# A change to a kernel

A Trainium2 kernel in Tile for eight cores. Each change is traced through the code before it is run; then its result is given, and at the end why.

## The inputs

From the reference program:

~~~python
D_MODEL = 1024
BATCH = 1
SEQ = 1024
DEPTH = 2
A_HEADS = 8
A_HEAD_DIM = 64
A_WIDTH = A_HEADS * A_HEAD_DIM
A_KV_RANK = 128
IDX_HEADS = 8
IDX_DIM = 64
TOPK_MAX = 256
Q_BLOCK = 128
POOL_WINDOWS = (2, 4, 8, 16)
POOL_WIDTH = D_MODEL - A_WIDTH
POOL_GROUP = POOL_WIDTH // len(POOL_WINDOWS)
EVEN_SPLITS = (A_WIDTH, A_WIDTH + A_KV_RANK, A_WIDTH + A_KV_RANK + IDX_HEADS * IDX_DIM, A_WIDTH + A_KV_RANK + IDX_HEADS * IDX_DIM + IDX_DIM, A_WIDTH + A_KV_RANK + IDX_HEADS * IDX_DIM + IDX_DIM + IDX_HEADS)
EVEN_IN = EVEN_SPLITS[-1] + POOL_WIDTH
C_HEADS = 8
C_HEAD_DIM = 128
C_WIDTH = C_HEADS * C_HEAD_DIM
CONV_WIDTH = 4
CHUNK = 64
ODD_SPLITS = (3 * C_WIDTH, 4 * C_WIDTH, 4 * C_WIDTH + C_HEADS)
ODD_IN = 4 * C_WIDTH + 2 * C_HEADS
D_FF = 4 * D_MODEL
N_EVEN = (DEPTH + 1) // 2
N_ODD = DEPTH // 2
ROPE_THETA = 10000.0
NORM_EPS = 1e-6
NEG_SCORE = -1e30
kernel_name = 'hybrid_dsa_pool_gdn_trunk'
~~~

The reference program's inputs, by name, type and shape, before any split over the cores:

~~~text
x: bfloat16 [1, 1024, 1024]
mix_norm: bfloat16 [2, 1024]
mlp_norm: bfloat16 [2, 1024]
w_ff1: bfloat16 [2, 1024, 4096]
w_ff2: bfloat16 [2, 4096, 1024]
ev_w_in: bfloat16 [1, 1024, 1736]
ev_kv_norm: bfloat16 [1, 128]
ev_w_uk: bfloat16 [1, 128, 64]
ev_w_uv: bfloat16 [1, 128, 64]
ev_pool_w: bfloat16 [1, 4, 128, 128]
ev_pool_scale: bfloat16 [1, 512]
ev_w_out: bfloat16 [1, 1024, 1024]
od_w_in: bfloat16 [1, 1024, 4112]
od_conv_w: bfloat16 [1, 4, 3072]
od_a_log: bfloat16 [1, 8]
od_dt_bias: bfloat16 [1, 8]
od_o_norm: bfloat16 [1, 128]
od_w_out: bfloat16 [1, 1024, 1024]
final_norm: bfloat16 [1024]
~~~

## The kernel

This version passes the check below. Parts that the changes do not touch are left out, as marked.

~~~python
from statistics import NormalDist
import numpy as np
import ml_dtypes
import concourse.bass as bass
from concourse import mybir
BF = mybir.dt.bfloat16
F = mybir.dt.float32
A = mybir.AluOpType
AF = mybir.ActivationFunctionType
X = mybir.AxisListType.X
ALL8 = [list(range(8))]
BIG = 1.0e30
PAD = 2.0 ** 102
NITER = 11
RING = 9
PIECES = ((0, 1), (2, 3), (4, 5), (6,), (7,))
PIECE = {b: (q, i) for q, p in enumerate(PIECES) for i, b in enumerate(p)}
def input_shard_spec():
    return {}
def _tables():
    pos = np.arange(1024)
    inv = (10000.0 ** (-np.arange(0, 64, 2, dtype=np.float32) / 64)).astype(np.float32)
# ... lines 23 to 57 left out
def kernel(tc, ins, outs):
    nc = tc.nc
    V, S, G, T, D = nc.vector, nc.scalar, nc.gpsimd, nc.tensor, nc.sync
# ... lines 61 to 67 left out
    def after(inst, dep):
        tc.add_manual_dep(inst.ins, dep.ins.name, mybir.DependencyInfo(mybir.DependencyClass.Sync, mybir.DependencyReason.DATA), reason="gate")
    def bc(ap, n):
        return ap.unsqueeze(2).broadcast_to([ap.shape[0], ap.shape[1], n])
    def mid(ap, n):
        return ap.unsqueeze(1).broadcast_to([ap.shape[0], n, ap.shape[1]])
    def blk(ap):
        return ap.rearrange("p (k t) -> p k t", t=128)
    def gather(dst, src):
        with tc.collective(replica_groups=ALL8, shared_outs=[dst], sems=1) as cc:
            (recv,) = cc.sems
            cc.remote_dma_broadcast_einops(dst, src, remote_sem=recv, repeat="R p f -> S p R f")
            cc.wait_inc(recv, 16, acquire=[dst])
    order = tc.manual_schedule(engines={mybir.EngineType.Activation, mybir.EngineType.Pool})
    with order, tc.sbuf_pool(name="cst", bufs=1) as cst, tc.sbuf_pool(name="ring", bufs=1) as ring, tc.psum_pool(name="ps", bufs=1) as ps:
        def pA(name):
            return ps.tile([128, 1024], F, name=name, tag="A", bufs=2)
        def pB(name, dt=F):
            return ps.tile([128, 512], F, name=name, tag="B", bufs=4) if dt is F else ps.tile([128, 1024], BF, name=name, tag="B", bufs=4)
        gate = [None]
        def wchunk(name, dmas):
            t = ring.tile([128, 4096], BF, name=name, tag="w", bufs=RING)
            for o, i in dmas(t[:]):
                d = D.dma_start(out=o, in_=i)
                if gate[0] is not None:
                    after(d, gate[0])
                    gate[0] = None
            return t[:]
        def full(src):
            return lambda t: [(t.rearrange("p (k c) -> p k c", k=4), src.rearrange("(k p) c -> p k c", p=128))]
        def cols(src):
            return lambda t: [(t.rearrange("p (k c) -> p k c", k=8), src.rearrange("(k p) c -> p k c", p=128))]
        def quart(src):
            return lambda t: [(t.rearrange("p (k c) -> p k c", k=16), src.rearrange("(k p) c -> p k c", p=128))]
        def table(name):
            S.preload_act_table_set(name)
        LNEXP, SILU, EXPT = "natural_log_exp_and_others", "silu_and_others", "exp_and_others"
        table(LNEXP)
        epst = cst.tile([128, 1], F, name="epst")
        V.memset(epst[:], 1e-6)
        def rpow(out, in_, p, scale=1.0):
            S.activation(out=out, in_=in_, func=AF.Ln, bias=epst[0:out.shape[0], :], scale=scale)
            S.activation(out=out, in_=out, func=AF.Exp, scale=p)
        hT = cst.tile([128, 8, 128], F, name="hT")
        tab = cst.tile([128, 96], F, name="tab")
        cb = cst.tile([128, 12, 128], BF, name="cb")
        cf = cst.tile([128, 128], F, name="cf")
        st = cst.tile([128, NITER + 1], F, name="st")
        rows = cst.tile([64, 128], BF, name="rows")
        g0 = cst.tile([128, 16], F, name="g0")
        vecs = cst.tile([128, 64], F, name="vecs")
        crow = cst.tile([12, 128], BF, name="crow")
        cvw = cst.tile([128, 12], F, name="cvw")
        hg = cst.tile([128, 8, 128], BF, name="hg")
        wh = cst.tile([128, 8, 3, 128], BF, name="wh")
        wba = cst.tile([128, 8, 2], BF, name="wba")
        hs2 = cst.tile([128, 2], BF, name="hs2")
        ident = cb[:, 0, :]
# ... lines 126 to 128 left out
        def load_w1(l, a=0, b=8):
            return [wchunk("w1_%d_%d" % (l, c), cols(ins["w_ff1"][l, :, c * 512:(c + 1) * 512])) for c in range(a, b)]
        def load_w2(l):
            return [wchunk("w2_%d_%d" % (l, c), quart(ins["w_ff2"][l, (c % 2) * 2048:(c % 2 + 1) * 2048, (c // 2) * 256:(c // 2 + 1) * 256])) for c in range(8)]
        def pH(name):
            return [pB(name + "0"), pB(name + "1")]
        def reg(hp, co):
            return hp[co % 2][:, (co // 2) * 128:(co // 2 + 1) * 128]
        def wout(hp, yT, wo, ks, first, last, co):
            for j, k in enumerate(ks):
                T.matmul(reg(hp, co), lhsT=wo[k // 4][:, (k % 4) * 1024 + co * 128:(k % 4) * 1024 + (co + 1) * 128], rhs=yT[:, k, :], start=(first and j == 0), stop=(last and j == len(ks) - 1), skip_group_check=True)
        def evac_h(hp, co, l):
            if l == 0:
                V.tensor_copy(out=hT[:, co, :], in_=reg(hp, co))
            else:
                V.tensor_tensor(out=hT[:, co, :], in0=reg(hp, co), in1=hT[:, co, :], op=A.add)
            S.activation(out=hg[:, co, :], in_=hT[:, co, :], func=AF.Copy, scale=vecs[:, 16 + 8 * l + co:17 + 8 * l + co])
        def ff1(l, w1, pool, mid_step):
            sq = pool.tile([128, 8, 128], BF, name="sq")
            S.activation(out=sq[:], in_=hT[:], func=AF.Square)
            aT = pool.tile([128, 32, 128], BF, name="aT")
            for c in range(8):
# ... lines 151 to 153 left out
                rl = pool.tile([128, 512], F, name="rl", bufs=2)
# ... lines 155 to 159 left out
        def mlp_t(l, w1, w2, pool, done):
            r2 = pool.tile([128, 128], F, name="r2")
            def scale(sq):
                rp = pB("rp")
                for k in range(8):
                    T.matmul(rp[:, 0:128], lhsT=ones, rhs=sq[:, k, :], start=(k == 0), stop=(k == 7))
                V.tensor_scalar(out=r2[:], in0=rp[:, 0:128], scalar1=1.0 / 1024, scalar2=1e-6, op0=A.mult, op1=A.add)
                V.reciprocal(out=r2[:], in_=r2[:])
            aT = ff1(l, w1, pool, scale)
            for co in range(8):
# ... lines 170 to 173 left out
                t = pool.tile([128, 128], F, name="mot", bufs=2)
# ... lines 175 to 177 left out
        with tc.sbuf_pool(name="att", bufs=1) as at:
            x0 = at.tile([128, 1024], BF, name="x0")
            xh = at.tile([16, 1024], BF, name="xh")
            wA = at.tile([128, 8, 200], BF, name="wA")
            wk2 = at.tile([128, 128], BF, name="wk2")
            pt = at.tile([128, 4, 128], BF, name="pt")
            ph = at.tile([16, 4, 128], BF, name="ph")
            pw = at.tile([128, 4, 128], BF, name="pw")
# ... lines 186 to 204 left out
            cmask = at.tile([128, 1040], F, name="cmask", tag="f32t")
            G.iota(cmask[:, 0:1024], pattern=[[1, 1024]], base=0, channel_multiplier=0, allow_small_or_imprecise_dtypes=True)
            G.tensor_scalar(out=cmask[:, 0:1024], in0=cmask[:, 0:1024], scalar1=tab[:, 64:65], scalar2=-BIG, op0=A.is_gt, op1=A.mult)
            warm = at.tile([128, 512], BF, name="warm", tag="pr", bufs=3)
# ... lines 209 to 221 left out
            xg = at.tile([128, 8, 128], F, name="xg", tag="f32s", bufs=3)
            hnT = at.tile([128, 2, 8, 128], BF, name="hnT")
# ... lines 224 to 230 left out
            scr = at.tile([128, 1024], BF, name="scr", tag="pr", bufs=3)
            ss = at.tile([128, 1], F, name="ss")
            rstd = at.tile([128, 1], F, name="rstd")
# ... lines 234 to 242 left out
            kvs = at.tile([128, 200], F, name="kvs")
            V.tensor_scalar(out=kvs[:], in0=pkv[:, 0:200], scalar1=rstd[:], scalar2=None, op0=A.mult)
            wi = kvs[:, 192:200]
            def rope(dst, src, nh, eng, tmp_tag):
                cos = mid(tab[:, 0:32], nh)
                sin = mid(tab[:, 32:64], nh)
                t1 = at.tile([128, nh, 32], F, name="rt1" + tmp_tag)
                t2 = at.tile([128, nh, 32], F, name="rt2" + tmp_tag)
# ... lines 251 to 258 left out
            ev1 = at.tile([128, 8, 128], BF, name="ev1")
            ev2 = at.tile([128, 8, 192], BF, name="ev2")
            gs1 = at.tile([128, 128], BF, name="gs1")
            gs2 = at.tile([128, 192], BF, name="gs2")
            def pack(src, dst, nm):
                kr = at.tile([128, 1, 64], F, name="kr" + nm)
                kd = at.tile([128, 2, 64], BF, name="kd" + nm)
                eng = V if nm == "i" else G
                rope(kr, src, 1, eng, "k" + nm)
                eng.tensor_copy(out=kd[:, 0, :], in_=kr[:, 0, :])
                eng.tensor_tensor(out=kd[:, 1, :], in0=kr[:, 0, :], in1=kd[:, 0, :], op=A.subtract)
                kp = pB("kp" + nm, BF)
                T.transpose(kp[:, 0:128], kd[:].rearrange("p a d -> p (a d)"), ident)
                V.tensor_copy(out=dst, in_=kp[:, 0:128])
            css = at.tile([128, 1], F, name="css")
            crs = at.tile([128, 1], F, name="crs")
            cscr = at.tile([128, 128], BF, name="cscr")
            S.activation(out=cscr[:], in_=kvs[:, 0:128], func=AF.Square, scale=float(128 ** -0.5), accum_out=css[:])
            rpow(crs[:], css[:], -0.5)
            cn = at.tile([128, 128], F, name="cn")
# ... lines 279 to 287 left out
            cT = at.tile([128, 128], F, name="cT")
            cTh = at.tile([128, 2, 128], BF, name="cTh")
# ... lines 290 to 292 left out
            for k in range(8):
                T.matmul(pqi[:, 0:512], lhsT=hnT[:, 1, k, :], rhs=wQI[:, k * 512:(k + 1) * 512], start=False, stop=(k == 7))
                if k == 4:
# ... lines 296 to 298 left out
                    kk = at.tile([128, 128], F, name="kk")
                    V.tensor_copy(out=kk[:], in_=kps[:, 0:128])
            def qk_rope(pp, eng):
                qr = at.tile([128, 8, 64], F, name="qr")
                rope(qr, pp, 8, eng, "q")
                return qr
            def heads_rope(qr, eng):
                hl = at.tile([128, 2, 8, 2, 64], BF, name="hl")
                S.copy(out=hl[:, 0, :, 0, :], in_=qr[:])
                cp = V.tensor_copy if eng is V else S.copy
                cp(out=hl[:, 0, :, 1, :], in_=hl[:, 0, :, 0, :])
                eng.tensor_tensor(out=hl[:, 1, :, 0, :], in0=qr[:], in1=hl[:, 0, :, 0, :], op=A.subtract)
                cp(out=hl[:, 1, :, 1, :], in_=hl[:, 1, :, 0, :])
                return hl
            def heads_T(hl, name, eng):
                qT = at.tile([128, 2, 8, 128], BF, name=name + "T")
                for z in range(2):
                    qps = pB(name + "tp", BF)
                    for hh in range(8):
                        T.transpose(qps[:, hh * 128:(hh + 1) * 128], hl[:, z, hh, :, :].rearrange("p a d -> p (a d)"), ident)
                    if z == 0 or eng is not V:
                        S.copy(out=qT[:, z, :, :].rearrange("p h t -> p (h t)"), in_=qps[:])
                    else:
                        V.tensor_copy(out=qT[:, z, :, :].rearrange("p h t -> p (h t)"), in_=qps[:])
                return qT
            pqs = at.tile([128, 512], F, name="pqs")
# ... lines 325 to 331 left out
            gt = at.tile([128, 1], BF, name="gt")
# ... lines 333 to 350 left out
            acc = at.tile([128, 1024], F, name="acc")
# ... lines 352 to 354 left out
            for hh in range(8):
# ... lines 356 to 359 left out
                rel = at.tile([128, 1024], F, name="rel", tag="f32s", bufs=3)
# ... lines 361 to 377 left out
            s2 = at.tile([128, 1], F, name="s2")
            sqj = at.tile([128, 256], BF, name="sqj")
            S.activation(out=sqj[:], in_=acc[:, 0:256], func=AF.Square, scale=1.0 / 16, accum_out=s2[:])
            s1 = at.tile([128, 1], F, name="s1")
            sig = at.tile([128, 1], F, name="sig")
            V.tensor_reduce(out=s1[:], in_=acc[:, 0:256], axis=X, op=A.add)
            V.tensor_scalar(out=s1[:], in0=s1[:], scalar1=1.0 / 256, scalar2=None, op0=A.mult)
            V.scalar_tensor_tensor(out=sig[:], in0=s1[:], scalar=s1[:], in1=s2[:], op0=A.mult, op1=A.subtract)
            V.tensor_scalar(out=sig[:], in0=sig[:], scalar1=-1.0, scalar2=1e-30, op0=A.mult, op1=A.max)
            S.activation(out=sig[:], in_=sig[:], func=AF.Ln)
            S.activation(out=sig[:], in_=sig[:], func=AF.Exp, scale=0.5)
            for hh in (6, 7):
                V.scalar_tensor_tensor(out=acc[:, 512:1024], in0=rels[hh][:, 512:1024], scalar=wi[:, hh:hh + 1], in1=acc[:, 512:1024], op0=A.mult, op1=A.add)
            S.activation(out=pqs[:], in_=pq[:, 0:512], func=AF.Copy, scale=rstd[:])
            q_r = qk_rope(pqs[:], G)
            yT = at.tile([128, 8, 128], BF, name="yT")
            xtp = pB("xtp", BF)
            for k in range(8):
                T.transpose(xtp[:, k * 16:(k + 1) * 16], xh[:, k * 128:(k + 1) * 128], ident[0:16, 0:16])
            cvp = pB("cvp", BF)
            T.transpose(cvp[:, 0:12], crow[:], ident[0:12, 0:12])
            S.copy(out=cvw[:], in_=cvp[:, 0:12])
            xhT = at.tile([128, 8, 16], BF, name="xhT")
            for k in range(8):
                S.activation(out=xhT[:, k, :], in_=xtp[:, k * 16:(k + 1) * 16], func=AF.Copy, scale=g0[:, k:k + 1])
            scrh = at.tile([16, 1024], BF, name="scrh", tag="pr", bufs=3)
            ssh = at.tile([16, 1], F, name="ssh")
            S.activation(out=scrh[:], in_=xh[:], func=AF.Square, scale=1.0 / 32, accum_out=ssh[:])
            rpow(ssh[:], ssh[:], -0.5)
            pu = pB("pu")
# ... lines 408 to 412 left out
            us = at.tile([128, 512], BF, name="us")
            uh = at.tile([16, 512], BF, name="uh")
            S.activation(out=us[:], in_=pu[:], func=AF.Copy, scale=rstd[:])
            S.activation(out=uh[:], in_=puh[0:16, :], func=AF.Copy, scale=ssh[:])
            pps = pB("pps")
            for g in range(4):
                s_ = slice(g * 128, (g + 1) * 128)
                T.matmul(pps[:, s_], lhsT=us[:, s_], rhs=pt[:, g, :], start=True, stop=False)
                T.matmul(pps[:, s_], lhsT=uh[:, s_], rhs=ph[:, g, :], start=False, stop=True)
            pooled = at.tile([128, 512], BF, name="pooled")
            S.copy(out=pooled[:], in_=pps[:])
            ybp = pB("ybp")
            for g in range(4):
                s_ = slice(g * 128, (g + 1) * 128)
                T.matmul(ybp[:, s_], lhsT=pw[:, g, :], rhs=pooled[:, s_], start=True, stop=True)
            for g in range(4):
                S.activation(out=yT[:, 4 + g, :], in_=ybp[:, g * 128:(g + 1) * 128], func=AF.Copy, scale=vecs[:, 32 + g:33 + g])
            q_hl = heads_rope(q_r, G)
            qT = heads_T(q_hl, "q", G)
            slog = at.tile([128, 8, 1024], F, name="slog")
            for hh in range(8):
                lp = pA("lp")
                for n in range(2):
                    for z in range(2):
                        T.matmul(lp[:, n * 512:(n + 1) * 512], lhsT=qT[:, z, hh, :], rhs=ev2[:, 4 * n:4 * n + 4, 0:128], start=(z == 0), stop=(z == 1))
                S.copy(out=slog[:, hh, :], in_=lp[:])
            hp = pH("hp")
            for co in range(8):
                T.matmul(reg(hp, co), lhsT=x0[:, co * 128:(co + 1) * 128], rhs=ident, start=(co < 2), stop=False, skip_group_check=True)
                wout(hp, yT, wo, (4, 5, 6, 7), False, False, co)
            sm = at.tile([128, 1024], F, name="sm", tag="f32s", bufs=3)
            G.tensor_tensor(out=sm[:], in0=acc[:], in1=cmask[:, 0:1024], op=A.add)
            thr0 = at.tile([128, 1], F, name="thr0")
            V.scalar_tensor_tensor(out=thr0[:], in0=tab[:, 67:68], scalar=sig[:], in1=s1[:], op0=A.mult, op1=A.add)
            stp = at.tile([128, NITER + 1], F, name="stp")
            V.tensor_scalar(out=stp[:], in0=st[:], scalar1=sig[:], scalar2=None, op0=A.mult)
            sb = at.tile([128, 1024], BF, name="sb", tag="pr", bufs=3)
            V.scalar_tensor_tensor(out=sb[:], in0=acc[:], scalar=thr0[:], in1=cmask[:, 0:1024], op0=A.subtract, op1=A.add)
            thr = at.tile([128, 1], F, name="thr")
            V.memset(thr[:], 0.0)
            cnt = at.tile([128, 1], F, name="cnt")
            ge = at.tile([128, 1], F, name="ge")
            junk = at.tile([128, 1024], BF, name="junk", tag="pr", bufs=3)
            for it in range(NITER):
                V.tensor_scalar(out=junk[:], in0=sb[:], scalar1=thr[:], scalar2=0.0, op0=A.is_ge, op1=A.add, accum_out=cnt[:])
                V.tensor_scalar(out=ge[:], in0=cnt[:], scalar1=256.5, scalar2=stp[:, it:it + 1], op0=A.is_ge, op1=A.mult)
                V.scalar_tensor_tensor(out=thr[:], in0=ge[:], scalar=stp[:, it + 1:it + 2], in1=thr[:], op0=A.subtract, op1=A.add)
            V.scalar_tensor_tensor(out=thr[:], in0=stp[:, NITER:NITER + 1], scalar=1.0, in1=thr[:], op0=A.mult, op1=A.add)
            V.tensor_tensor(out=thr[:], in0=thr[:], in1=tab[:, 65:66], op=A.min)
            gsel = at.tile([128, 1040], F, name="gsel", tag="f32t")
            G.memset(gsel[:, 1024:1040], -PAD)
            V.tensor_scalar(out=junk[:], in0=sb[:], scalar1=thr[:], scalar2=0.0, op0=A.is_ge, op1=A.add, accum_out=cnt[:])
            V.scalar_tensor_tensor(out=gsel[:, 0:1024], in0=junk[:], scalar=-2.0 * BIG, in1=sm[:], op0=A.mult, op1=A.add)
            need = at.tile([128, 1], F, name="need")
            i8 = at.tile([128, 8], F, name="i8")
            cap = at.tile([128, 8], F, name="cap")
            G.iota(i8[:], pattern=[[1, 8]], base=0, channel_multiplier=0, allow_small_or_imprecise_dtypes=True)
            G.tensor_scalar(out=need[:], in0=cnt[:], scalar1=-1.0, scalar2=256.0, op0=A.mult, op1=A.add)
            G.tensor_tensor(out=need[:], in0=need[:], in1=tab[:, 66:67], op=A.mult)
            G.tensor_scalar(out=cap[:], in0=i8[:], scalar1=need[:], scalar2=-2.0 * PAD, op0=A.is_ge, op1=A.mult)
            G.tensor_scalar(out=cap[:], in0=cap[:], scalar1=PAD, scalar2=None, op0=A.add)
            m8 = at.tile([128, 8], F, name="m8")
            V.max(out=m8[:], in_=gsel[:, 0:1024])
            V.tensor_tensor(out=m8[:], in0=m8[:], in1=cap[:], op=A.min)
            V.match_replace(out=gsel[:], in_to_replace=m8[:], in_values=gsel[:], imm_value=-2.0 * BIG)
            mb = at.tile([128, 1024], BF, name="mb")
            V.tensor_scalar(out=mb[:], in0=gsel[:, 0:1024], scalar1=-1.5 * BIG, scalar2=-BIG, op0=A.is_gt, op1=A.mult)
            sums = at.tile([128, 9], F, name="sums")
            rs = at.tile([128, 8], F, name="rs")
            def soft(hh):
                ml = slog[:, hh, :]
                mx = at.tile([128, 1], F, name="mx", bufs=8)
                V.tensor_tensor_reduce(out=ml, in0=ml, in1=mb[:], scale=1.0, scalar=-3.0e38, op0=A.add, op1=A.max, accum_out=mx[:])
                return ml, mx
            def soft2(hh, ml, mx):
                nmx = at.tile([128, 1], F, name="nmx", bufs=4)
                G.tensor_scalar(out=nmx[:], in0=mx[:], scalar1=-0.125, scalar2=None, op0=A.mult)
                pr = at.tile([128, 1024], BF, name="pr", tag="pr", bufs=3)
                if hh < 7:
                    S.activation(out=pr[:], in_=ml, func=AF.Exp, scale=0.125, bias=nmx[:], accum_out=sums[:, hh:hh + 1])
                else:
                    for n in range(2):
                        S.activation(out=pr[:, n * 512:(n + 1) * 512], in_=ml[:, n * 512:(n + 1) * 512], func=AF.Exp, scale=0.125, bias=nmx[:], accum_out=sums[:, 7 + n:8 + n])
                    G.tensor_tensor(out=sums[:, 7:8], in0=sums[:, 7:8], in1=sums[:, 8:9], op=A.add)
                return pr
            ptps, pTs, yp, yas, mls, prs = {}, {}, {}, {}, {}, {}
            def s_(h):
                mls[h] = soft(h)
            def e_(h):
                prs[h] = soft2(h, *mls[h])
            def t_(h, n=None):
                ptps[h, n] = ps.tile([128, 1024], BF, name="ptp", tag="A", bufs=2)
                o = 0 if n is None else 4 * n
                for kb in range(8 if n is None else 4):
                    T.transpose(ptps[h, n][:, kb * 128:(kb + 1) * 128], prs[h][:, (o + kb) * 128:(o + kb + 1) * 128], ident)
            def c_(h, eng, n=None):
                if h not in pTs:
                    pTs[h] = at.tile([128, 8, 128], BF, name="pT", bufs=3)
                o, w = (0, 8) if n is None else (4 * n, 4)
                out, in_ = pTs[h][:, o:o + w, :].rearrange("p k t -> p (k t)"), ptps[h, n][:, 0:w * 128]
                if eng is S:
                    S.copy(out=out, in_=in_)
                else:
                    V.tensor_copy(out=out, in_=in_)
            def v_(h, kbs=range(8)):
                if h % 2 == 0 and h // 2 not in yp:
                    yp[h // 2] = pB("yps")
                for kb in kbs:
                    T.matmul(yp[h // 2][:, (h % 2) * 64:(h % 2 + 1) * 64], lhsT=pTs[h][:, kb, :], rhs=ev2[:, kb, 128:192], start=(kb == 0), stop=(kb == 7))
            def y_(j):
                yas[j] = at.tile([128, 2, 64], BF, name="ya", bufs=2)
                V.reciprocal(out=rs[:, 2 * j:2 * j + 2], in_=sums[:, 2 * j:2 * j + 2])
                V.tensor_tensor(out=yas[j][:], in0=yp[j][:, 0:128].rearrange("p (h d) -> p h d", h=2), in1=bc(rs[:, 2 * j:2 * j + 2], 64), op=A.mult)
            def x_(j):
                yas[j, "t"] = pB("ytp", BF)
                T.transpose(yas[j, "t"][:, 0:128], yas[j][:].rearrange("p a d -> p (a d)"), ident)
            def z_(j):
                V.tensor_copy(out=yT[:, j, :], in_=yas[j, "t"][:, 0:128])
            def w_(j):
                for co in range(8):
                    wout(hp, yT, wo, (j,), False, j == 3, co)
                if j == 3:
                    for co in range(8):
                        evac_h(hp, co, 0)
            with tc.sbuf_pool(name="smx", bufs=1), tc.manual_schedule(engines={mybir.EngineType.PE, mybir.EngineType.DVE}):
                s_(0); e_(0); s_(1); e_(1); s_(2); e_(2)
                t_(0); s_(3); c_(0, V); t_(1); c_(1, S); v_(0); t_(2); e_(3)
                s_(4); c_(2, V); v_(1); y_(0); s_(5); e_(4); t_(3); v_(2); x_(0); c_(3, S); z_(0); e_(5)
                s_(6); t_(4); c_(4, V); w_(0); v_(3); t_(5); s_(7); e_(6); c_(5, V); y_(1); t_(6); e_(7); x_(1); c_(6, V); z_(1)
                v_(4); v_(5); y_(2); t_(7, 0); c_(7, V, 0); x_(2); t_(7, 1); c_(7, V, 1); z_(2); w_(1); v_(6); v_(7)
                y_(3); w_(2); x_(3); z_(3); w_(3)
        with tc.sbuf_pool(name="gdn", bufs=1) as gd:
            hs = gd.tile([128, 2], F, name="hs")
            dg = gd.tile([128, 12, 128], BF, name="dg")
            for j in range(12):
                G.tensor_scalar(out=dg[:, j, :], in0=ident, scalar1=cvw[:, j:j + 1], scalar2=None, op0=A.mult)
            zz = [[gd.tile([128, 4, 128], BF, name="zz%d_%d" % (lv, g)) for g in range(2)] for lv in range(6)]
            for lv in range(6):
                for g in range(2):
                    G.tensor_copy(out=zz[lv][g][:], in_=mid(ident, 4))
            evf = [gd.tile([128, 8, 64 * len(p_)], F, name="evh%d" % q) for q, p_ in enumerate(PIECES)]
            snf = [gd.tile([128, 64 * len(p_)], F, name="snd%d" % q) for q, p_ in enumerate(PIECES)]
            evh = [e[:].bitcast(BF) for e in evf]
            snd = [e[:].bitcast(BF) for e in snf]
            rsn = gd.tile([128, 129], F, name="rsn")
            rev = gd.tile([128, 8, 129], F, name="rev")
            rb = rev[:, :, 0:128]
            rc = rev[:, :, 128]
            def hnt(k, r0, r1_):
                q, i = PIECE[k]
                return evh[q][:, r0:r1_, i * 128:(i + 1) * 128]
            def proj_k(ks, ns=(0, 1)):
                for n in ns:
                    for k in ks:
                        T.matmul(kp_[n][:], lhsT=wh[:, k, 1, :], rhs=hnt(k, 4 * n, 4 * n + 4), start=(k == 0), stop=(k == 7))
            with tc.sbuf_pool(name="mlp0", bufs=1) as mp, tc.manual_schedule(engines={mybir.EngineType.PE, mybir.EngineType.DVE}):
                w2a = load_w2(0)
                sqn = mp.tile([128, 8, 128], BF, name="sqn")
# ... lines 571 to 574 left out
                def stat(co):
                    if co == 0:
                        stn.append(pB("stn"))
                    T.matmul(stn[0][:, 0:128], lhsT=ones, rhs=sqn[:, co, :], start=(co == 0), stop=(co == 7), skip_group_check=True)
                    T.matmul(stn[0][:, 128:129], lhsT=sqn[:, co, :], rhs=ones[:, 0:1], start=False, stop=(co == 7), skip_group_check=True)
                def send(dst, src, i):
                    cc[0].remote_dma_broadcast_einops(dst, src, remote_sem=cc[0].sems[i], repeat="R p f -> S p R f")
                def done0(co):
                    q, i = PIECE[co]
                    S.activation(out=snd[q][:, i * 128:(i + 1) * 128], in_=hT[:, co, :], func=AF.Copy, scale=vecs[:, 8 + co:9 + co])
                    V.tensor_tensor(out=sqn[:, co, :], in0=hT[:, co, :], in1=hT[:, co, :], op=A.mult)
                    if not cc:
# ... lines 587 to 604 left out
            gt2 = gd.tile([128, 1], F, name="gt2")
# ... lines 606 to 609 left out
            with tc.sbuf_pool(name="gdn2", bufs=1) as g2, tc.manual_schedule(engines={mybir.EngineType.PE, mybir.EngineType.DVE}):
# ... lines 611 to 613 left out
                xp = [g2.tile([128, 1028], BF, name="xp%d" % c) for c in range(3)]
                for c in range(3):
                    G.memset(xp[c][:, 0:3], 0.0)
                def pj(c, n):
                    return kp_[n][:] if c == 1 else vqp[c][:, n * 512:(n + 1) * 512]
                def proj(c, ks, ns=(0, 1)):
                    for n in ns:
                        for k in ks:
                            T.matmul(pj(c, n), lhsT=wh[:, k, c, :], rhs=hnt(k, 4 * n, 4 * n + 4), start=(k == 0), stop=(k == 7))
                def proj_ba(ks):
                    for k in ks:
                        for n in range(8):
                            T.matmul(bap[:, 2 * n:2 * n + 2], lhsT=hnt(k, n, n + 1).rearrange("p a t -> p (a t)"), rhs=wba[:, k, :], start=(k == 0 and n == 0), stop=(k == 7), skip_group_check=True)
                def evac_p(c, n):
                    V.tensor_tensor(out=blk(xp[c][:, 3 + 512 * n:515 + 512 * n]), in0=blk(pj(c, n)), in1=rb[:, 4 * n:4 * n + 4, :], op=A.mult)
                qsT = g2.tile([128, 1024], BF, name="qsT")
                ksT = [g2.tile([128, 512], BF, name="ksT%d" % g) for g in range(2)]
                vs = g2.tile([128, 1024], BF, name="vs")
                def conv(c, out, n, js=(0, 1, 2, 3)):
                    for j in js:
                        T.matmul(out, lhsT=dg[:, 4 * c + j, :], rhs=xp[c][:, n * 512 + j:n * 512 + j + 512], start=(j == 0), stop=(j == 3))
# ... lines 635 to 640 left out
                ba = g2.tile([128, 2, 8], F, name="ba")
                na = g2.tile([128, 2, 8], F, name="na")
                ax = g2.tile([128, 8], F, name="ax")
# ... lines 644 to 647 left out
                ea = g2.tile([128, 1], F, name="ea")
# ... lines 649 to 653 left out
                gl = g2.tile([128, 8], F, name="gl")
                V.tensor_tensor(out=gl[:], in0=ax[:], in1=na[:, 1, :], op=A.add)
                V.tensor_scalar(out=gl[:], in0=gl[:], scalar1=ea[:], scalar2=-1.0, op0=A.mult, op1=A.mult)
                glh = g2.tile([128, 2, 8], BF, name="glh")
                V.tensor_copy(out=glh[:, 0, :], in_=gl[:])
                V.tensor_tensor(out=glh[:, 1, :], in0=gl[:], in1=glh[:, 0, :], op=A.subtract)
                lnb = g2.tile([128, 8], F, name="lnb")
                V.scalar_tensor_tensor(out=lnb[:], in0=ba[:, 0, :], scalar=0.0, in1=na[:, 0, :], op0=A.min, op1=A.subtract)
                table(EXPT)
                sqk = g2.tile([128, 1024], BF, name="sqk")
                cpk, ek = [], []
                for n in range(2):
                    cpk.append(pB("cpk"))
                    conv(1, cpk[n][:], n)
                    ek.append(g2.tile([128, 512], F, name="ek%d" % n))
                    S.activation(out=ek[n][:], in_=cpk[n][:], func=AF.Tanh, scale=0.5)
                def k_silu(n):
                    V.scalar_tensor_tensor(out=ksT[n][:], in0=ek[n][:], scalar=1.0, in1=cpk[n][:], op0=A.add, op1=A.mult)
                def k_sq(n):
                    V.tensor_tensor(out=sqk[:, n * 512:(n + 1) * 512], in0=ksT[n][:], in1=ksT[n][:], op=A.mult)
                beta = g2.tile([128, 8], F, name="beta")
# ... lines 675 to 677 left out
                gc = g2.tile([128, 8], F, name="gc")
                V.tensor_copy(out=gc[:], in_=gcp[:, 0:8])
                ngc = g2.tile([128, 8], F, name="ngc")
                V.tensor_scalar(out=ngc[:], in0=gc[:], scalar1=-1.0, scalar2=None, op0=A.mult)
                sqq = g2.tile([128, 1024], BF, name="sqq")
                ks2 = g2.tile([128, 8], F, name="ks2")
                rib = g2.tile([128, 8], F, name="rib")
                ri = g2.tile([128, 8], F, name="ri")
                D1 = [g2.tile([128, 4, 128], BF, name="D1_%d" % g) for g in range(2)]
                LT = [g2.tile([128, 4, 128], BF, name="LT%d" % g) for g in range(2)]
                xX = [g2.tile([128, 4, 128], BF, name="xX%d" % g) for g in range(2)]
                xT = [g2.tile([128, 4, 128], BF, name="xT%d" % g) for g in range(2)]
                d1p, kkp = [None, None], [None, None]
                ssk = pB("ssk")
                def pe_kk(g):
                    kkp[g] = pB("kkp")
                    for n in range(4):
                        s_ = slice(n * 128, (n + 1) * 128)
                        T.matmul(kkp[g][:, s_], lhsT=ksT[g][:, s_], rhs=ksT[g][:, s_], start=True, stop=True)
                def pe_ss(g):
                    for n in range(4):
                        m = 4 * g + n
                        T.matmul(ssk[:, m:m + 1], lhsT=sqk[:, m * 128:(m + 1) * 128], rhs=ones[:, 0:1], start=True, stop=True, skip_group_check=True)
                def pe_gp(gp):
                    for n in range(8):
                        for z in range(2):
                            T.matmul(gp[:, n * 128:(n + 1) * 128], lhsT=glh[:, z, n:n + 1].broadcast_to([128, 128]), rhs=tri, start=(n % 4 == 0 and z == 0), stop=(z == 1), skip_group_check=True)
                def inv_k(g, steps=(0, 1, 2)):
                    h_ = slice(4 * g, 4 * g + 4)
                    if 0 in steps:
                        V.tensor_scalar(out=ks2[:, h_], in0=ssk[:, h_], scalar1=4e-6, scalar2=None, op0=A.add)
                    if 1 in steps:
                        V.reciprocal(out=ri[:, h_], in_=ks2[:, h_])
                    if 2 in steps:
                        V.tensor_tensor(out=rib[:, h_], in0=ri[:, h_], in1=beta[:, h_], op=A.mult)
                def row_sums(out, n, m, stop):
                    for z in range(2):
                        T.matmul(out[:, n * 128:(n + 1) * 128], lhsT=glh[:, z, m:m + 1].broadcast_to([128, 128]), rhs=tri, start=False, stop=(stop and z == 1), skip_group_check=True)
                def pe_decay(g):
                    d1p[g] = pB("d1p")
                    for n in range(4):
                        T.matmul(d1p[g][:, n * 128:(n + 1) * 128], lhsT=ident, rhs=cb[:, 2, :], start=(n == 0), stop=False, skip_group_check=True)
                    for n in range(4):
                        row_sums(d1p[g], n, 4 * g + n, True)
                def exp_d1(g):
                    for n in range(4):
                        S.activation(out=D1[g][:, n, :], in_=d1p[g][:, n * 128:(n + 1) * 128], func=AF.Exp, bias=ngc[:, 4 * g + n:4 * g + n + 1])
                kks = g2.tile([128, 4, 128], BF, name="kks")
                def system(g):
                    for n in range(4):
                        m = 4 * g + n
                        src = kkp[g][:, n * 128:(n + 1) * 128]
                        if g == 0:
                            V.scalar_tensor_tensor(out=LT[g][:, n, :], in0=src, scalar=rib[:, m:m + 1], in1=D1[g][:, n, :], op0=A.mult, op1=A.mult)
                            inv_k(1, (n - 1,))
                        else:
                            S.activation(out=kks[:, n, :], in_=src, func=AF.Copy, scale=rib[:, m:m + 1])
                    if g == 1:
                        V.tensor_tensor(out=LT[g][:], in0=kks[:], in1=D1[g][:], op=A.mult)
                    V.tensor_tensor(out=LT[g][:], in0=LT[g][:], in1=mid(ident, 4), op=A.subtract)
                    V.tensor_tensor(out=xT[g][:], in0=LT[g][:], in1=mid(cb[:, 4, :], 4), op=A.mult)
                def base(g):
                    xp2 = pB("xp2", BF)
                    for n in range(4):
                        T.transpose(xp2[:, n * 128:(n + 1) * 128], xT[g][:, n, :], ident)
                    V.tensor_copy(out=xX[g][:].rearrange("p n t -> p (n t)"), in_=xp2[:, 0:512])
# ... lines 744 to 764 left out
                base(0)
                system(1)
                proj(2, (4, 5))
                base(1)
                proj(2, (6,))
                pw_ = g2.tile([128, 8], F, name="pw_")
                G.memset(pw_[:, 0:8], 0.5)
                D2 = g2.tile([128, 8, 128], BF, name="D2")
                egb = g2.tile([128, 1024], BF, name="egb")
                gls = g2.tile([128, 8], F, name="gls")
                el = g2.tile([128, 8], F, name="el")
                egl = g2.tile([128, 8], F, name="egl")
                fb = g2.tile([128, 8], F, name="fb")
                vk = g2.tile([128, 8, 2, 128], BF, name="vk")
                kdat = g2.tile([128, 8, 2, 128], BF, name="kdat")
                gq = g2.tile([128, 8, 2, 128], BF, name="gq")
                kn = g2.tile([128, 8, 128], BF, name="kn")
                hold = {}
                def v_end():
                    proj(2, (7,))
                    evac_p(2, 0)
                    evac_p(2, 1)
                def q_proj(*ks):
                    def f():
                        if 0 in ks:
                            vqp[0] = pA("qp_")
                        proj(0, ks)
                        if 7 in ks:
                            evac_p(0, 0)
                            evac_p(0, 1)
                    return f
                V.tensor_copy(out=gls[:], in_=blk(gp[:])[:, :, 127])
                V.tensor_tensor(out=el[:], in0=gls[:], in1=gc[:], op=A.subtract)
                S.activation(out=fb[:], in_=gc[:], func=AF.Exp)
                G.tensor_scalar(out=fb[:], in0=fb[:], scalar1=-1.0, scalar2=None, op0=A.mult)
                def act_small():
                    S.activation(out=el[:], in_=el[:], func=AF.Exp)
                    S.activation(out=egl[:], in_=gls[:], func=AF.Exp)
                    G.tensor_tensor(out=gq[:, :, 0, :], in0=mid(ident, 8), in1=bc(egl[:], 128), op=A.mult)
                def act_egb(n):
                    S.activation(out=egb[:, n * 512:(n + 1) * 512], in_=gp[:, n * 512:(n + 1) * 512], func=AF.Exp)
                def pe_kn():
                    ktm = pB("ktm", BF)
                    for n in range(8):
                        T.transpose(ktm[:, n * 128:(n + 1) * 128], ksT[n // 4][:, (n % 4) * 128:(n % 4 + 1) * 128], ident)
                    S.copy(out=kn[:].rearrange("p n t -> p (n t)"), in_=ktm[:])
                    G.tensor_tensor(out=vk[:, :, 1, :], in0=kn[:], in1=bc(fb[:], 128), op=A.mult)
                    G.tensor_tensor(out=kdat[:, :, 0, :], in0=kn[:], in1=bc(el[:], 128), op=A.mult)
                    G.tensor_tensor(out=ks2[:], in0=ks2[:], in1=pw_[:, 0:8], op=A.pow)
                    for g in range(2):
                        G.tensor_tensor(out=D2[:, 4 * g:4 * g + 4, :], in0=D1[g][:], in1=mid(ident, 4), op=A.add)
                def pe_v(ns):
                    def f():
                        if 0 in ns:
                            hold["v"] = pA("cpv")
                        cp = hold["v"]
                        for n in ns:
                            for j in range(4):
                                T.matmul(cp[:, n * 128:(n + 1) * 128], lhsT=xp[2][:, n * 128 + j:n * 128 + j + 128], rhs=dg[:, 8 + j, :], start=(j == 0), stop=(j == 3))
                    return f
                def act_v():
                    for n in range(2):
                        S.activation(out=vs[:, n * 512:(n + 1) * 512], in_=hold["v"][:, n * 512:(n + 1) * 512], func=AF.Silu)
                        eng = V if n == 0 else G
                        eng.tensor_tensor(out=vk[:, 4 * n:4 * n + 4, 0, :], in0=blk(vs[:, n * 512:(n + 1) * 512]), in1=bc(ks2[:, 4 * n:4 * n + 4], 128), op=A.mult)
                def pe_q(n, js):
                    def f():
                        if n == 0 and 0 in js:
                            hold["q"] = pA("cpq")
                        conv(0, hold["q"][:, n * 512:(n + 1) * 512], n, js)
                    return f
                def act_q(n):
                    h_ = slice(n * 512, (n + 1) * 512)
                    S.activation(out=qsT[:, h_], in_=hold["q"][:, h_], func=AF.Silu)
                def dve_q(n):
                    h_ = slice(n * 512, (n + 1) * 512)
                    V.tensor_tensor(out=gq[:, 4 * n:4 * n + 4, 1, :], in0=blk(qsT[:, h_]), in1=blk(egb[:, h_]), op=A.mult)
                def dve_at(hf):
                    qkp = pB("qkp")
                    for n in range(4):
                        T.matmul(qkp[:, n * 128:(n + 1) * 128], lhsT=ksT[hf][:, n * 128:(n + 1) * 128], rhs=qsT[:, hf * 512 + n * 128:hf * 512 + (n + 1) * 128], start=True, stop=True)
                    V.tensor_tensor(out=kdat[:, 4 * hf:4 * hf + 4, 1, :], in0=blk(qkp[:]), in1=D2[:, 4 * hf:4 * hf + 4, :], op=A.mult)
                zT = g2.tile([128, 8, 128], BF, name="zT")
                zr = [g2.tile([128, 4, 128], F, name="zr%d" % hf) for hf in range(2)]
                zps = []
                def pe_z(hd, ks):
                    for k in ks:
                        q, i = PIECE[k]
                        T.matmul(zps[hd // 4][:, (hd % 4) * 128:(hd % 4 + 1) * 128], lhsT=wz[hd // 4][:, k * 512 + (hd % 4) * 128:k * 512 + (hd % 4 + 1) * 128], rhs=snd[q][:, i * 128:(i + 1) * 128], start=(k == 0), stop=(k == 7))
                def evac_z(hf):
                    V.tensor_tensor(out=zr[hf][:], in0=blk(zps[hf][:, 0:512]), in1=mid(rsn[:, 0:128], 4), op=A.mult)
                    S.activation(out=zT[:, 4 * hf:4 * hf + 4, :], in_=zr[hf][:], func=AF.Silu)
                def act_vq():
                    act_v()
                    act_q(0)
# ... lines 860 to 871 left out
                    def half(ap, u):
                        return ap.rearrange("p n (b u s) -> p (n b) u s", u=2, s=sz)[:, :, u, :]
                    def half1(ap, u):
                        return ap.rearrange("p (b u s) -> p b u s", u=2, s=sz)[:, :, u, :]
# ... lines 876 to 897 left out
                vkc = [g2.tile([128, 2, 2, 128], BF, name="vkc%d" % u) for u in range(4)]
                AQ = [g2.tile([128, 2, 2, 128], BF, name="AQ%d" % u) for u in range(4)]
                def prod_v(u):
                    vp = pB("vp")
                    for n in range(2):
                        m = 2 * u + n
                        T.matmul(vp[:, n * 256:(n + 1) * 256], lhsT=xT[u // 2][:, m % 4, :], rhs=vk[:, m, :, :].rearrange("p a d -> p (a d)"), start=True, stop=True)
                    for n in range(2):
                        dst, sc, src = vkc[u][:, n, :, :].rearrange("p a d -> p (a d)"), rib[:, 2 * u + n:2 * u + n + 1], vp[:, n * 256:(n + 1) * 256]
                        if u % 2 == 0:
                            V.tensor_scalar(out=dst, in0=src, scalar1=sc, scalar2=None, op0=A.mult)
                        else:
                            S.activation(out=dst, in_=src, func=AF.Copy, scale=sc)
                def prod_q(u):
                    mq = pB("mq")
                    for n in range(2):
                        m = 2 * u + n
                        s_ = slice(n * 256, (n + 1) * 256)
                        T.matmul(mq[:, s_], lhsT=ident, rhs=gq[:, m, :, :].rearrange("p a d -> p (a d)"), start=True, stop=False)
                        T.matmul(mq[:, s_], lhsT=vkc[u][:, n, 1, :], rhs=kdat[:, m, :, :].rearrange("p a d -> p (a d)"), start=False, stop=True)
                    dst = AQ[u][:].rearrange("p n a d -> p (n a d)")
                    if u % 2 == 0:
                        V.tensor_copy(out=dst, in_=mq[:])
                    else:
                        S.copy(out=dst, in_=mq[:])
# ... lines 923 to 934 left out
                ssq = g2.tile([128, 8], F, name="ssq")
                St = [None]
                oss = g2.tile([128, 8], F, name="oss")
                osq = g2.tile([128, 128], BF, name="osq", bufs=2)
                og = g2.tile([128, 8, 128], BF, name="og")
                fo = g2.tile([128, 8], F, name="fo")
                ob = g2.tile([128, 8, 128], BF, name="ob")
                ops_ = []
                def f_scale(sl):
                    f_row(sl)
                    f_pow(sl)
                def f_row(sl):
                    V.scalar_tensor_tensor(out=fo[:, sl], in0=oss[:, sl], scalar=1.0 / 128, in1=ssq[:, sl], op0=A.mult, op1=A.add)
                def f_pow(sl):
                    S.activation(out=fo[:, sl], in_=fo[:, sl], func=AF.Ln)
                    S.activation(out=fo[:, sl], in_=fo[:, sl], func=AF.Exp, scale=-0.5)
                def o_out(eng, m):
                    if eng is S:
                        S.activation(out=ob[:, m, :], in_=og[:, m, :], func=AF.Copy, scale=fo[:, m:m + 1])
                    else:
                        eng.tensor_scalar(out=ob[:, m, :], in0=og[:, m, :], scalar1=fo[:, m:m + 1], scalar2=None, op0=A.mult)
                def square_o(n):
                    V.tensor_copy(out=og[:, n, :], in_=ops_[n])
                    S.activation(out=osq[:], in_=og[:, n, :], func=AF.Square, accum_out=oss[:, n:n + 1])
                for n in range(8):
# ... lines 960 to 962 left out
                    if n < 7:
# ... lines 964 to 967 left out
                        sn = g2.tile([128, 128], BF, name="sn", bufs=3)
# ... lines 969 to 999 left out
                oal = g2.tile([128, 8, 128], BF, name="oal")
# ... lines 1001 to 1004 left out
                gt3 = g2.tile([128, 1], BF, name="gt3")
# ... lines 1006 to 1015 left out
                oT = g2.tile([128, 8, 128], BF, name="oT")
# ... lines 1017 to 1028 left out
        with tc.sbuf_pool(name="mlp1", bufs=1) as mp:
            gfin = mp.tile([128, 1024], BF, name="gfin")
            D.dma_start(out=gfin[:], in_=ins["final_norm"][:].unsqueeze(0).broadcast_to([128, 1024]))
            w2b = load_w2(1)
            yaf = mp.tile([128, 8, 512], F, name="yal")
            ysf = mp.tile([128, 512], F, name="ysd")
            yal = yaf[:].bitcast(BF)
            ysd = ysf[:].bitcast(BF)
            rsc = mp.tile([128, 8, 1], F, name="rsc")
            rsd = mp.tile([128, 1], F, name="rsd")
            yo = mp.tile([128, 8, 1024], BF, name="yo")
            hk = mp.tile([128, 1024], F, name="hk")
            r2 = mp.tile([128, 1], F, name="r2")
            sso = mp.tile([128, len(PIECES)], F, name="sso")
            sst = mp.tile([128, 1], F, name="sst")
            def token_major(sq):
                rp = pB("rp")
                for k in range(8):
                    T.matmul(rp[:, 0:1], lhsT=sq[:, k, :], rhs=ones[:, 0:1], start=(k == 0), stop=(k == 7))
                V.tensor_scalar(out=r2[:], in0=rp[:, 0:1], scalar1=1.0 / 1024, scalar2=1e-6, op0=A.mult, op1=A.add)
                V.reciprocal(out=r2[:], in_=r2[:])
                htp = pA("htp")
                for k in range(8):
                    T.transpose(htp[:, k * 128:(k + 1) * 128], hT[:, k, :], identF)
                for n in range(2):
                    S.copy(out=hk[:, n * 512:(n + 1) * 512], in_=htp[:, n * 512:(n + 1) * 512])
            aT = ff1(1, w1b, mp, token_major)
            table(LNEXP)
            with tc.collective(replica_groups=ALL8, shared_outs=[yaf[:, :, 64 * p_[0]:64 * (p_[-1] + 1)] for p_ in PIECES] + [rsc[:]], sems=len(PIECES) + 1) as cc:
                for i, p_ in enumerate(PIECES):
# ... lines 1059 to 1065 left out
                    sj = mp.tile([128, 256], BF, name="sj", bufs=2)
# ... lines 1067 to 1086 left out
~~~

## The check

Each version is built for the chip and then run in the instruction-level simulator with its race detector on. The run must end, and the outputs must be finite and agree with the reference within bounds. A version can fail by a data race, a semaphore race, a deadlock, NaN or inf, wrong values, a read of memory that it has not written, or a refusal by the build. The simulator fills memory that was never written with NaN and refuses most reads of bytes that still belong to an earlier tile. Tile gives a tile its slot at its first write; tiles of one tag take their slots in the order in which the code first writes them, while other ready work may be reordered; a deadlock over slots is found when the kernel is built.

## Change 1, to the kernel above

~~~diff
--- before.py
+++ after.py
@@ -435,7 +435,7 @@
                 for n in range(2):
                     for z in range(2):
                         T.matmul(lp[:, n * 512:(n + 1) * 512], lhsT=qT[:, z, hh, :], rhs=ev2[:, 4 * n:4 * n + 4, 0:128], start=(z == 0), stop=(z == 1))
-                S.copy(out=slog[:, hh, :], in_=lp[:])
+                S.activation(out=slog[:, hh, :], in_=lp[:], func=AF.Copy, scale=-0.125)
             hp = pH("hp")
             for co in range(8):
                 T.matmul(reg(hp, co), lhsT=x0[:, co * 128:(co + 1) * 128], rhs=ident, start=(co < 2), stop=False, skip_group_check=True)
@@ -476,23 +476,31 @@
             V.tensor_tensor(out=m8[:], in0=m8[:], in1=cap[:], op=A.min)
             V.match_replace(out=gsel[:], in_to_replace=m8[:], in_values=gsel[:], imm_value=-2.0 * BIG)
             mb = at.tile([128, 1024], BF, name="mb")
-            V.tensor_scalar(out=mb[:], in0=gsel[:, 0:1024], scalar1=-1.5 * BIG, scalar2=-BIG, op0=A.is_gt, op1=A.mult)
+            V.tensor_scalar(out=mb[:], in0=gsel[:, 0:1024], scalar1=-1.5 * BIG, scalar2=BIG, op0=A.is_gt, op1=A.mult)
             sums = at.tile([128, 9], F, name="sums")
             rs = at.tile([128, 8], F, name="rs")
             def soft(hh):
                 ml = slog[:, hh, :]
                 mx = at.tile([128, 1], F, name="mx", bufs=8)
-                V.tensor_tensor_reduce(out=ml, in0=ml, in1=mb[:], scale=1.0, scalar=-3.0e38, op0=A.add, op1=A.max, accum_out=mx[:])
+                if hh in (5, 7):
+                    V.tensor_reduce(out=mx[:], in_=half_[hh][:, 512:768], axis=X, op=A.min)
+                else:
+                    V.tensor_tensor_reduce(out=ml, in0=ml, in1=mb[:], scale=1.0, scalar=3.0e38, op0=A.add, op1=A.min, accum_out=mx[:])
                 return ml, mx
+            half_ = {}
+            def g_(hh):
+                ml = slog[:, hh, :]
+                m = half_[hh] = at.tile([128, 768], F, name="hmin", bufs=2)
+                G.tensor_tensor(out=ml, in0=ml, in1=mb[:], op=A.add)
+                G.tensor_tensor(out=m[:, 0:512], in0=ml[:, 0:512], in1=ml[:, 512:1024], op=A.min)
+                G.tensor_tensor(out=m[:, 512:768], in0=m[:, 0:256], in1=m[:, 256:512], op=A.min)
             def soft2(hh, ml, mx):
-                nmx = at.tile([128, 1], F, name="nmx", bufs=4)
-                G.tensor_scalar(out=nmx[:], in0=mx[:], scalar1=-0.125, scalar2=None, op0=A.mult)
                 pr = at.tile([128, 1024], BF, name="pr", tag="pr", bufs=3)
                 if hh < 7:
-                    S.activation(out=pr[:], in_=ml, func=AF.Exp, scale=0.125, bias=nmx[:], accum_out=sums[:, hh:hh + 1])
+                    S.activation(out=pr[:], in_=ml, func=AF.Exp, scale=-1.0, bias=mx[:], accum_out=sums[:, hh:hh + 1])
                 else:
                     for n in range(2):
-                        S.activation(out=pr[:, n * 512:(n + 1) * 512], in_=ml[:, n * 512:(n + 1) * 512], func=AF.Exp, scale=0.125, bias=nmx[:], accum_out=sums[:, 7 + n:8 + n])
+                        S.activation(out=pr[:, n * 512:(n + 1) * 512], in_=ml[:, n * 512:(n + 1) * 512], func=AF.Exp, scale=-1.0, bias=mx[:], accum_out=sums[:, 7 + n:8 + n])
                     G.tensor_tensor(out=sums[:, 7:8], in0=sums[:, 7:8], in1=sums[:, 8:9], op=A.add)
                 return pr
             ptps, pTs, yp, yas, mls, prs = {}, {}, {}, {}, {}, {}
@@ -535,10 +543,10 @@
                     for co in range(8):
                         evac_h(hp, co, 0)
             with tc.sbuf_pool(name="smx", bufs=1), tc.manual_schedule(engines={mybir.EngineType.PE, mybir.EngineType.DVE}):
-                s_(0); e_(0); s_(1); e_(1); s_(2); e_(2)
+                g_(5); g_(7); s_(0); e_(0); s_(1); e_(1); s_(2); e_(2)
                 t_(0); s_(3); c_(0, V); t_(1); c_(1, S); v_(0); t_(2); e_(3)
-                s_(4); c_(2, V); v_(1); y_(0); s_(5); e_(4); t_(3); v_(2); x_(0); c_(3, S); z_(0); e_(5)
-                s_(6); t_(4); c_(4, V); w_(0); v_(3); t_(5); s_(7); e_(6); c_(5, V); y_(1); t_(6); e_(7); x_(1); c_(6, V); z_(1)
+                s_(4); c_(2, V); v_(1); y_(0); s_(6); s_(5); e_(4); t_(3); v_(2); x_(0); c_(3, S); z_(0); e_(5)
+                t_(4); c_(4, V); w_(0); v_(3); t_(5); s_(7); e_(6); c_(5, V); y_(1); t_(6); e_(7); x_(1); c_(6, V); z_(1)
                 v_(4); v_(5); y_(2); t_(7, 0); c_(7, V, 0); x_(2); t_(7, 1); c_(7, V, 1); z_(2); w_(1); v_(6); v_(7)
                 y_(3); w_(2); x_(3); z_(3); w_(3)
         with tc.sbuf_pool(name="gdn", bufs=1) as gd:
@@ -736,11 +744,13 @@
                         V.tensor_tensor(out=LT[g][:], in0=kks[:], in1=D1[g][:], op=A.mult)
                     V.tensor_tensor(out=LT[g][:], in0=LT[g][:], in1=mid(ident, 4), op=A.subtract)
                     V.tensor_tensor(out=xT[g][:], in0=LT[g][:], in1=mid(cb[:, 4, :], 4), op=A.mult)
-                def base(g):
-                    xp2 = pB("xp2", BF)
+                xp2 = {}
+                def base_t(g):
+                    xp2[g] = pB("xp2", BF)
                     for n in range(4):
-                        T.transpose(xp2[:, n * 128:(n + 1) * 128], xT[g][:, n, :], ident)
-                    V.tensor_copy(out=xX[g][:].rearrange("p n t -> p (n t)"), in_=xp2[:, 0:512])
+                        T.transpose(xp2[g][:, n * 128:(n + 1) * 128], xT[g][:, n, :], ident)
+                def base_v(g):
+                    V.tensor_copy(out=xX[g][:].rearrange("p n t -> p (n t)"), in_=xp2[g][:, 0:512])
                 proj(2, (0,))
                 k_silu(0)
                 pe_decay(0)
@@ -762,10 +772,12 @@
                 proj(2, (3,))
                 gp = pA("gp")
                 pe_gp(gp)
-                base(0)
+                base_t(0)
                 system(1)
+                base_v(0)
                 proj(2, (4, 5))
-                base(1)
+                base_t(1)
+                base_v(1)
                 proj(2, (6,))
                 pw_ = g2.tile([128, 8], F, name="pw_")
                 G.memset(pw_[:, 0:8], 0.5)
~~~

### Trace

1. Hunks in order.
   - (a) The `slog` evacuation becomes an ACT Copy with `scale=-0.125`; `lp` is on PSUM tag A.
   - (b) `mb` takes `+BIG` instead of `-BIG`. `soft` uses a min seeded with 3.0e38, and for heads 5 and 7 a `V.tensor_reduce` of `half_[hh][:, 512:768]`. The new `g_` runs three Pool operations into the new tag `hmin` ([128, 768] F, bufs=2).
   - (c) `soft2` drops `nmx` (bufs=4) and uses `scale=-1.0, bias=mx[:]`.
   - (d) The schedule places `g_(5); g_(7)` first and moves `s_(6)` ahead of `s_(5)`.
   - (e) `base` splits into `base_t` and `base_v`, with `base_v(0)` after `system(1)`; PSUM tag B holds `xp2[g]`.

2. Does the sign change stay consistent? A selected entry of `gsel` lies near -2e30, so `is_gt -1.5e30` gives 0 and `mb`=0. An unselected or causally masked entry gives 1 and `mb`=+1e30. With s = -logit/8, `ml` is s for a selected entry and about 1e30 otherwise. The minimum is -max(logit/8). `exp(-ml + mx)` is exp(logit/8 - max), and a masked entry gives exp(-1e30)=0. The old form was exp(0.125·logit - 0.125·max), so the values agree. The seed 3.0e38 is above 1e30 and below the fp32 maximum. No inf arises.

3. Do heads 5 and 7 cover every column? `m[:, 0:512]` is the minimum of columns 0..511 against 512..1023. `m[:, 512:768]` is the minimum of `m` 0..255 against 256..511. The reduce over 256 columns then covers all 1024. The add rewrites `ml` in place before the reduce. `soft` skips its own add for these heads, so the mask is added once. Every byte of `hmin` is written before it is read: 0:512 by the second operation, 512:768 by the third.

4. Are the operands legal? The Pool operands `ml`, `mb` and `m` are all SBUF, so the Trainium skill's rule that GpSimd cannot access PSUM is kept. Both `mb` (bf16) and `ml` (fp32) start at partition 0. `mx` is a [128, 1] fp32 pointer bias. `V.tensor_reduce` runs along the free axis.

5. Is the Pool to DVE to ACT path ordered? `g_` reads `mb`, written by the last DVE line before `sums`, and `slog`, written by ACT. `s_(5)` reads `half_[5]`, and `e_(5)` reads `ml` written by Pool and `mx` written by DVE. All are tiles, so Tile generates the waits. Between consecutive Pool operations each core reads only its own 16 partitions; partition count and start partition are equal throughout.

6. Can the new order deadlock? Pool order is the `cap` operations, then `g_(5)`, then `g_(7)`. They need only `mb` and `slog`, both earlier work. On DVE, `s_(6); s_(5)` waits for `g_(5)`, which waits for nothing later than `mb`. First trip: `s_(0)`, `e_(0)`. Middle: `s_(4)`, `s_(6)`, `s_(5)`, `e_(4)`. Last: `s_(7)` after `t_(5)`. First writes of tag `pr` still run e_0 to e_7, so `pr` of head 5 waits for `t_(2)`, and that of head 6 for `t_(3)`, both earlier on PE. `mx` has 8 slots for 8 heads, so holding one longer blocks nobody. `hmin` has two slots for two tiles. No cycle appears.

7. Can `xp2[0]` stay live across `system(1)`? `system(1)` reads `kkp[1]`, `D1[1]` and `rib`. No PE call stands between `base_t(0)` and `system(1)`, so `kkp[1]` must have been assigned before `base_t(0)`. On DVE, `system(1)` therefore waits on no PE work behind `xp2[0]`. `base_v(0)` follows it and frees the bank before `base_v(1)`. `base_t(1)` waits for `xT[1]` from `system(1)`, which waits for neither. `proj(2, (4, 5))` uses `vqp`, not a new tile of tag B. The lines between 744 and 764 are left out, but no new allocation precedes the old ones.

8. Does the space still hold? `hmin` adds 2×3072=6144 bytes per partition, and `nmx` returns 4×32=128 with 32-byte padding: net 6016. The printed tiles allow a sum, taking tile lines as printed.
   - `cst`: hT 4096, wh 6144, cb 3072, hg 2048, cf 512, tab 384, rows, vecs and crow 768, the small ones 288: 17312.
   - `ring`: 9×8192=73728. Together 91040.
   - `att` loads and shared tags: x0 and xh 4096, wA 3200, wk2 256, pt/ph/pw 3072, f32t 4160, pr 6144, f32s 12288, hnT 4096: 37312.
   - `att` keys: ss/rstd 64, kvs 800, the rope temporaries 512+2048, ev1/ev2 5120, gs1/gs2 640, two kr and two kd 1024, css/crs 64, cscr 256, cn/cT/cTh/kk 2048: 12576, giving 49888.
   - `att` queries: qr 2048, hl 4096, two `name + "T"` tiles 8192, pqs 2048, gt 32, acc 4096: 20512, giving 70400.
   - `att` middle: sqj 512, s1/s2/sig 96, yT 2048, xhT 256, ssh 32, us/uh/pooled 3072, slog 32768: 38784, giving 109184.
   - `att` end: the threshold and cap tiles 320, mb 2048, sums/rs 96, mx 256, nmx 128, pT 6144, ya 512: 9504, giving 118688.

9. The total before is 91040+118688=209728. The Trainium skill's SBUF page gives 224 KiB active less 16 KiB of descriptor scratch, about 208 KiB or 212992 bytes. The passing kernel fits with about 3,100 to spare. After the change the total is 215744, over by 2752 against the page's 212992.

10. Can anything give those bytes back? `hmin` has its own tag and does not share `f32s`, `f32t` or `pr`. The pool `smx` is opened but nothing is allocated from it, and `hmin` comes from `at`, which is open until the end of the attention. `slog`, `mb`, `pT` and `ring` all belong to pools open at that time.

11. How firm is the sum? Two assumptions matter. The index heads' `heads_T` call is left out; a name equal to "q" would share one 4096-byte slot and leave 211648, which fits. The function takes `name` as a parameter and the tile is `name + "T"`, so distinct names are likelier. The second is that the 16 KiB scratch is reserved; without it the limit would be 229376 and the kernel would fit.

12. Weighing. The arithmetic, the Pool path, the order and the split of `base` all close. The one open fault is space in `att`: 6144 new bytes against about 3,100 free. It would be met first, when the build allocates, on every schedule. The forecast is a refusal by the build for lack of SBUF space, held with moderate confidence because of step 11. If the space does hold, the riskiest new access is the read of `half_[5]` by `V.tensor_reduce`, closed by the third Pool operation writing `m[:, 512:768]`.

Verdict before the run: the build refuses it (chance of passing: 42 in 100).

### Result

The version was refused by the build.

~~~text
AssertionError: tensor_tensor on nc.gpsimd: min with in0 dt.float32, in1 dt.float32 and out dt.float32 has no Pool-engine datapath: with a floating-point out the Pool engine runs only pow, or add, subtract and mult on floating-point inputs (neuron-cc: NCC_IBIR766 "the Pool engine only supports pow/add/subtract/mult for float TensorTensor", or NCC_IXCG966 / NCC_IXCG083 when in0 is a 32- or 64-bit integer); use nc.vector.tensor_tensor
~~~

## Trying a fix

The message names a `tensor_tensor` on `nc.gpsimd` with `min`, both inputs and the output float32. For a `tensor_tensor` with a floating-point output Pool runs only pow, or add, subtract and mult. The change brings two such lines, both in `g_`: the fold of `ml[:, 0:512]` against `ml[:, 512:1024]` into `m[:, 0:512]`, and the fold of `m` 0:256 against 256:512. `slog` and `hmin` are both F, so either line fits the message; `g_(5)` meets the first one first. The `add` of `mb` before them is allowed. A repair has to supply the minimum of 1024 columns from another engine. `soft` already reduces on DVE, so its `V.tensor_reduce` can read all of `ml`, and `half_` and `hmin` then have no use. The mask add stays on Pool.

~~~diff
--- before.py
+++ after.py
@@ -484,15 +484,11 @@
                 mx = at.tile([128, 1], F, name="mx", bufs=8)
                 if hh in (5, 7):
-                    V.tensor_reduce(out=mx[:], in_=half_[hh][:, 512:768], axis=X, op=A.min)
+                    V.tensor_reduce(out=mx[:], in_=ml, axis=X, op=A.min)
                 else:
                     V.tensor_tensor_reduce(out=ml, in0=ml, in1=mb[:], scale=1.0, scalar=3.0e38, op0=A.add, op1=A.min, accum_out=mx[:])
                 return ml, mx
-            half_ = {}
             def g_(hh):
                 ml = slog[:, hh, :]
-                m = half_[hh] = at.tile([128, 768], F, name="hmin", bufs=2)
                 G.tensor_tensor(out=ml, in0=ml, in1=mb[:], op=A.add)
-                G.tensor_tensor(out=m[:, 0:512], in0=ml[:, 0:512], in1=ml[:, 512:1024], op=A.min)
-                G.tensor_tensor(out=m[:, 512:768], in0=m[:, 0:256], in1=m[:, 256:512], op=A.min)
             def soft2(hh, ml, mx):
                 pr = at.tile([128, 1024], BF, name="pr", tag="pr", bufs=3)
~~~

No `min` is left on Pool. The reduce reads the 1024 columns that Pool's add wrote, so Tile orders DVE after Pool, and ACT after both. Without `hmin` the change takes no new SBUF and returns the 128 bytes of `nmx`, so the space doubt of step 8 falls away. What remains is what the refusal hid: the min forms on DVE, the negative scales, and the longer life of `xp2[0]` on tag B. All look sound. Chance of passing: 85 in 100.

The patched version passed the check.

The run confirms that the build accepts the Pool add with a DVE reduce over `ml`, and that the outputs agree; it was not run on a chip. The patch cures the fault for the check. It gives up the two folds on Pool, so for heads 5 and 7 DVE reduces 1024 columns instead of 256. No other printed Pool call uses `min`. No run tested the sign change or the `base` split alone.

## Why change 1 failed

The deciding rule comes from the build's message: it is a limit of the operation together with its dtypes, and it holds even where every operand lies in SBUF. Before the change no printed line broke that rule: the printed Pool `tensor_tensor` calls use add, subtract, mult and pow, while the elementwise `min` calls, such as the one on `m8`, and the softmax reduction go to `V`.

On a chip. The build refuses this version, so no program exists and nothing reaches a chip.

The trace in hindsight. A refusal was forecast, but by a wrong cause: SBUF space. Step 4 decided it falsely: "Are the operands legal?" was answered from memory and start partition, and the operation `A.min` on float32 was never tested. Step 12 repeats the error when it says the Pool path closes and space is "the one open fault", and its claim that the space fault "would be met first" is false too. Step 1 (b) is inexact as well: of the three Pool operations in `g_`, the first writes `ml`, which is `slog`, and only the other two write `hmin`.

Steps 8, 9 and 12 rest on left-out lines: "over by 2752" follows from the sums printed there, but they assume distinct `heads_T` names, and the left-out tiles are not counted or excluded by any printed line. The result does not settle whether `hmin` fits; the patched version has no `hmin`, so that doubt is absent there.

The patched version keeps the sign change, `soft2` without `nmx`, the Pool add in `g_`, the new order of heads and the `base_t`/`base_v` split. Its pass supports steps 2 and 7, and steps 5 and 6 as far as they concern that add and the order. The fold in step 3 and the `hmin` slots in step 6 stay not run.

To carry over. When elementwise work moves to the Pool engine, check each call's operation together with its input and output dtypes, not only its memory and shape: for a tensor_tensor with a floating-point output the build accepts there only pow, or add, subtract and mult on floating-point inputs, so a float32 `min` is refused.
